# A change to a kernel

A Trainium2 kernel in raw Bass. Each change is traced through the code before it is run; then its result is given, and at the end why.

## The inputs

From the reference program:

~~~python
D_MODEL = 1024
BATCH = 1
SEQ = 512
DEPTH = 2
GRID_W = 64
CTX_LEN = 256
EPS = 1e-6
FOURIER_HEADS = 4
FOURIER_HEAD_DIM = D_MODEL // 8
FOURIER_WIDTH = FOURIER_HEADS * FOURIER_HEAD_DIM
HEAD_DIM = 64
N_Q_HEADS = (D_MODEL // 2) // HEAD_DIM
N_KV_HEADS = 2
GQA_GROUP = N_Q_HEADS // N_KV_HEADS
ATTN_WIDTH = N_Q_HEADS * HEAD_DIM
KV_WIDTH = N_KV_HEADS * HEAD_DIM
Q_END = FOURIER_WIDTH + ATTN_WIDTH
IN_WIDTH = Q_END + 2 * KV_WIDTH
MIX_WIDTH = FOURIER_WIDTH + ATTN_WIDTH
WINDOW = 128
BLOCK = 128
ROPE_THETA = 10000.0
POOL_WINDOWS = (2, 4, 8, 16)
POOL_GROUP = D_MODEL // len(POOL_WINDOWS)
FFN_HIDDEN = ((-(-8 * D_MODEL // 3)) + 255) // 256 * 256
N_EVEN = (DEPTH + 1) // 2
N_ODD = DEPTH // 2
DEPTH_2 = 1
MEM_LEN = 256
NSA_HEADS = 8
NSA_KV_HEADS = 2
NSA_GROUP = NSA_HEADS // NSA_KV_HEADS
SB_HEADS = 8
MIX_WIDTH_2 = (NSA_HEADS + SB_HEADS) * HEAD_DIM
CMP_LEN = 32
CMP_STRIDE = 16
CMP_HIDDEN = 256
SEL_BLOCK = 64
SEL_TOPK = 16
WINDOW_2 = 512
Q_BLOCK = 128
def setup_inputs(seed=0):
    out = dict(first_inputs(seed))
    for name, value in second_inputs(seed + 1).items():
        if name != "x":
            out[name + "_2"] = value
    return out
def setup_inputs(seed=0):
    import zlib
    import numpy as np
    out = dict(_drawn_inputs(seed))
    spreads = {}
    factors = {'ctx': 3.263,
     'norm_mix_g': 3.261,
     'attn_sink': 64.0,
     'nsa_q_norm_2': 8.0,
     'nsa_kc_norm_2': 8.0,
     'nsa_ks_norm_2': 8.0,
     'nsa_kw_norm_2': 8.0,
     'cmp_pos_k_2': 8.0,
     'cmp_pos_v_2': 3.285,
     'mem_x_norm_2': 8.0,
     'mem_kv_norm_2': 8.0,
     'mem_q_norm_2': 8.0,
     'mem_k_norm_2': 8.0,
     'ffn2_norm_2': 3.237}
    for name, (base, spread) in spreads.items():
        noise = np.random.default_rng([zlib.crc32(name.encode()), seed]).standard_normal(out[name].shape)
        drawn = base * np.exp(spread * noise) if base else spread * noise
        out[name] = __import__('jax').numpy.asarray(drawn.astype(out[name].dtype))
    for name, factor in factors.items():
        out[name] = (out[name] * factor).astype(out[name].dtype)
    return out
~~~

## The kernel

This version passes the check below. Parts that the changes do not touch are left out, as marked.

~~~python
from contextlib import ExitStack
import numpy as np
import concourse.bass as bass
from concourse import mybir
ALU = mybir.AluOpType
ACT = mybir.ActivationFunctionType
AXX = mybir.AxisListType.X
F32 = mybir.dt.float32
F32R = mybir.dt.float32r
BF16 = mybir.dt.bfloat16
I32 = mybir.dt.int32
P = 128
T = 512
NC = 8
# ... lines 15 to 17 left out
LC = 256
NCMP = 31
# ... lines 20 to 50 left out
    def up(self, *keys):
        return self._raise(1, keys)
# ... lines 53 to 59 left out
        self.kc, self.cols = src.shape[1], src.shape[2]
def weight_units(A):
# ... lines 62 to 64 left out
    def ada(kind, layer, j, k):
# ... lines 66 to 76 left out
    for _ in range(5):
# ... lines 78 to 113 left out
class Job:
    def __init__(self, name, n, heads, width, at, scores, masks, values, group):
        self.name, self.n, self.par, self.heads, self.width, self.at = name, n, n % 2, heads, width, at
        self.scores, self.masks, self.values = scores, masks, values
        self.groups = [values[b:b + group] for b in range(0, len(values), group)]
        self.sink = self.gate = self.valid = None
        self.first = self.last = True
    def banks(self, g):
        return range(self.at(g) // 512, (self.at(g) + self.width - 1) // 512 + 1)
def program(nc, A, out, tables):
    ctx = ExitStack()
    with ctx:
        def signal(name):
            return Signal(ctx.enter_context(nc.semaphore(name)), tables.setdefault(name, {}))
        MM, ST, SC, PT, AO = (signal(n) for n in ("pe_product", "pe_statistic", "pe_scores", "pe_turned", "pe_attended"))
        WHI, AX, AE, EX, AF = (signal(n) for n in ("act_weight_hi", "act_split", "act_copied", "act_exp", "act_function"))
        WLO, VX, VE, VS, VA, VF = (signal(n) for n in ("dve_weight_lo", "dve_split", "dve_copied", "dve_softmax",
                                                       "dve_modulation", "dve_result"))
# ... lines 132 to 134 left out
        LAND = {n: signal("landed_" + n) for n in ("consts", "mem", "x", "ctx", "masks", "b1", "kTs", "kcTs", "icnt", "b2", "w2c",
                                                   "sel", "pos", "ksT", "kwT", "out")}
        def sb(name, shape, dt=F32, stack=ctx):
            return stack.enter_context(nc.sbuf_tensor(name, shape, dt))
        def sbr(name, shape, dt=F32):
            return ctx.enter_context(nc.sbuf_tensor(name, shape, dt, side="right"))
        ps = ctx.enter_context(nc.psum_tensor("ps", [P, 8 * 512], F32))
        pb = [ps[:, i * 512:(i + 1) * 512] for i in range(8)]
        xh = sb("xh", [P, NC, T], F32R)
        xl = sb("xl", [P, NC, T], F32R)
# ... lines 145 to 148 left out
        acc = sbr("acc", [P, 1024])
# ... lines 150 to 152 left out
        ada = [sbr("ada0", [P, 48]), sbr("ada1", [P, 48])]
# ... lines 154 to 158 left out
        tmp = [sbr(f"tmp{i}", [P, 512]) for i in range(4)]
        ssum = sbr("ssum", [P, 512])
        sm = sbr("sm", [P, 2, 16])
        hs = sbr("hs", [P, 4, 8])
        dum = sbr("dum", [P, 1])
        first = ExitStack()
        mh = sb("mh", [P, NC, LC], F32R, first)
        ml = sb("ml", [P, NC, LC], F32R, first)
        part = ExitStack()
        fb = [sb(f"fb{n}", [P, 2, 1024], F32, part) for n in range(6)]
        ctT = sb("ctT", [P, NC, LC], F32, part)
        mmT = sb("mmT", [P, NC, LC], F32, part)
# ... lines 171 to 177 stand in the diff
        qT = sb("qT", [P, 4, T], F32, part)
        kT = sb("kT", [P, T], F32, part)
        kTs = sb("kTs", [P, T], F32, part)
        kcT = sb("kcT", [P, LC], F32, part)
        kcTs = sb("kcTs", [P, LC], F32, part)
# ... lines 183 to 193 stand in the diff
            if f == 2:
                xp = sb("xp", [P, NC, T + 16], F32, part)
                sa = sb("sa", [P, 2, T + 16], F32, part)
                icnt = sb("icnt", [P, 4, 2, 8], F32, part)
                part.close()
            hidden[f] = sb(f"hh{f}", [P, NF, T], F32R, part), sb(f"hl{f}", [P, NF, T], F32R, part)
            part.close()
        second = ExitStack()
        w2c = acc[:, 0:512].rearrange("p (z c n) -> p z c n", z=2, c=2)
        b2c = acc[:, 512:1024]
# ... lines 204 to 219 left out
        part = ExitStack()
# ... lines 221 to 227 left out
        part.close()
        part = ExitStack()
        pr2 = sb("pr2", [P, 2, 4, T], F32, part)
        pt2 = sb("pt2", [P, 2, 4 * T], F32, part)
        part.close()
        second.close()
        part = ExitStack()
# ... lines 235 to 239 left out
        part.close()
        ss2, rsx = acc[:, 0:512], acc[:, 512:1024]
# ... lines 242 to 245 left out
        def v_(name, c=0, w=1):
            return vec[:, VEC[name][0] + c:VEC[name][0] + c + w]
        def k_(name):
            return cst[:, CST[name]:CST[name] + 1]
        def b_(name, w=128, o=0):
            return bcs[:, BCS[name] + o:BCS[name] + o + w]
        def b1(name, w=128, o=0):
            return b1c[:, B1C[name] + o:B1C[name] + o + w]
# ... lines 254 to 259 left out
        chunks = [u.tag[:2] for u in units if u.kind == "ada" and u.tag[2] == 3]
        before = {c: chunks[i - 1] for i, c in enumerate(chunks) if i}
        finish = {}
        for i, u in enumerate(units):
            if u.kind == "ada" and u.tag[2] == 3 and i > of[("out", 0)]:
                finish[max(w for w in worder if w < i)] = u.tag[:2]
        def halves(u):
            s, n = place[u] % 2, units[u].kc * units[u].cols
            return [w[s][:, 0:n].rearrange("p (k n) -> p k n", k=units[u].kc) for w in (wh, wl)]
        at = {"act": 0, "dve": 0}
        def act_weights(e, u):
            while at["act"] < len(worder) and worder[at["act"]] <= u:
                k, i = at["act"], worder[at["act"]]
                n = units[i].kc * units[i].cols
# ... lines 274 to 276 left out
                e.copy(wh[k % 2][:, 0:n], raw[i % 2][:, 0:n]).then_inc(*WHI.up(i))
                at["act"] += 1
        def dve_units(e, u):
            while at["dve"] <= u:
                i = at["dve"]
                at["dve"] += 1
                r = raw[i % 2]
                if units[i].kind == "w":
                    n, s = units[i].kc * units[i].cols, place[i] % 2
                    e.wait_ge(*WHI[i])
                    e.tensor_tensor(wl[s][:, 0:n], r[:, 0:n], wh[s][:, 0:n].bitcast(F32), ALU.subtract).then_inc(*WLO.up(i))
                elif units[i].kind == "ada":
                    layer, j, k = units[i].tag
                    e.wait_ge(*RAW[i % 2][i])
                    for kk in range(2):
                        w = r[:, kk * 1024:(kk + 1) * 1024]
                        col = sc[:, 2 * k + kk, 0:1]
                        if 2 * k + kk == 0:
                            if (layer, j) in before:
                                e.wait_ge(*MM[("ada", *before[layer, j])])
                            e.wait_ge(*AF["silu c"])
                            e.tensor_scalar(acc[:, :], w, col, None, ALU.mult).then_inc(*VA.up((i, kk)))
                        else:
                            e.wait_ge(*VA[(i, 0) if kk else (i - 1 if units[i - 1].kind == "ada" else i - 2, 1)])
                            e.scalar_tensor_tensor(out=acc[:, :], in0=w, scalar=col, in1=acc[:, :], op0=ALU.mult,
                                                   op1=ALU.add).then_inc(*VA.up((i, kk), *([i, ("sum", layer, j, k)] if kk else [])))
        def next_w(u):
            return worder[min(place[u] + 1, len(worder) - 1)]
        def act_ahead(e, u):
# ... lines 306 to 319 stand in the diff
                c = finish[u]
                if before[c] != (0, 3):
                    e.wait_ge(*VA[("m", *before[c])])
                pe_modulation(e, *c)
        def dve_finish(e, u):
            if u in finish:
                dve_modulation(e, *finish[u])
        def mm3(e, dst, ah, al, bh, bl, start, stop):
            e.matmul(dst, ah, bh, start=start, stop=False)
            e.matmul(dst, ah, bl, start=False, stop=False)
            return e.matmul(dst, al, bh, start=False, stop=stop)
        def split_ready(e, stage, k):
            e.wait_ge(*VX[stage, k])
        def pe_proj(e, bank, u, col, src_h, src_l, stage=None, nk=NC, k0=0, start=True, stop=True, n=T):
            hi, lo = halves(u)
            for k in range(nk):
                if stage is not None:
                    split_ready(e, stage, k0 + k)
                m = mm3(e, pb[bank][:, 0:n], hi[:, k, col:col + P], lo[:, k, col:col + P], src_h[:, k0 + k, 0:n],
# ... lines 339 to 349 left out
        def pe_proj_tok(e, bank, u, c0, cols, src_h, src_l, tb):
            hi, lo = halves(u)
            s = slice(tb * P, (tb + 1) * P)
            for k in range(NC):
                m = mm3(e, pb[bank][:, 0:cols], src_h[:, k, s], src_l[:, k, s], hi[:, k, c0:c0 + cols], lo[:, k, c0:c0 + cols],
                        k == 0, k == NC - 1)
            return m
        def pe_sums(e, key, src, heads, n):
            nb, ind = (n + P - 1) // P, cst[:, 256:384:64] if heads == 2 else k_("one")
# ... lines 359 to 361 left out
            m.then_inc(*ST.up(("sums", key)))
        def act_root(e, key, i, heads, n, mean):
            nb = (n + P - 1) // P
            w = P if nb > 1 else n
            e.wait_ge(*ST["sums", key])
# ... lines 367 to 374 left out
        def pe_spread(e, key, i, heads, n, bank, sq=None, o=0):
# ... lines 376 to 379 left out
            m.then_inc(*ST.up(("spread", key)))
# ... lines 381 to 399 left out
        def act_norm(e, key, dh, n, shift):
            for c in range(NC):
# ... lines 402 to 406 left out
                m.then_inc(*AX.up((key, c)))
        def dve_norm(e, key, src, n, factor, shift, dh, dl, bank):
            def scaled(c):
                if c > 2:
                    e.wait_ge(*VX[key, c - 3])
                e.scalar_tensor_tensor(out=tmp[c % 3][:, 0:n], in0=src[:, c, 0:n], scalar=factor(c), in1=pb[bank][:, 0:n],
                                       op0=ALU.mult, op1=ALU.mult).then_inc(*VF.up(("scaled", key, c)))
            e.wait_ge(*ST["spread", key])
            scaled(0)
            for c in range(NC):
                if c < NC - 1:
                    scaled(c + 1)
                e.wait_ge(*AX[key, c])
# ... lines 420 to 424 left out
                m.then_inc(*VX.up((key, c)))
# ... lines 426 to 436 left out
        def dve_head_scaled(e, key, src, gain, n):
            e.wait_ge(*ST["spread", key])
# ... lines 439 to 443 left out
        def pe_rope(e, key, rot, src, n=T):
            e.matmul(pb[5][:, 0:n], rot, src, start=True, stop=True).then_inc(*ST.up(("rot", key)))
        def dve_rope(e, key, i, src, cos, sin, scale, n=T):
            e.wait_ge(*ST["rot", key])
            e.scalar_tensor_tensor(out=tmp[i][:, 0:n], in0=pb[5][:, 0:n], scalar=scale, in1=sin, op0=ALU.mult,
                                   op1=ALU.mult).then_inc(*VF.up(("rotated", key)))
# ... lines 450 to 455 left out
        def score_groups(J):
            return [(J.k0 + i, J.groups[i]) for i in range(len(J.groups))]
        def turned(J, k):
            return (VE if k % 2 else AE)[J.name, "turn", k]
# ... lines 460 to 524 left out
        def pe_turn(e, J, banks=(4, 5, 7)):
            e.wait_ge(*VS[J.name, "diagonal", J.n])
            for k, group in score_groups(J):
                if k >= len(banks):
                    e.wait_ge(*turned(J, k - len(banks)))
                bank = pb[banks[k % len(banks)]]
                for b, (col, w, v) in enumerate(group):
                    for g in range(J.heads):
                        o = (b * J.heads + g) * P
                        m = e.matmul(bank[0:w, o:o + P], prs[J.name][:, J.par, g, col:col + w], diagonal(J)[:, g],
                                     start=True, stop=True, skip_group_check=True)
                m.then_inc(*PT.up((J.name, k), *([(J.name, "of", J.n)] if k == J.k0 + len(J.groups) - 1 else [])))
# ... lines 537 to 544 left out
        def act_turn(e, J, banks=(4, 5, 7)):
            for i, (k, src, dst) in enumerate(turn_parts(J, 0, banks)):
                e.wait_ge(*PT[J.name, k])
                if i == 0 and J.n > 1:
                    e.wait_ge(*AO[J.name, J.n - 2])
                e.copy(dst, src).then_inc(*AE.up((J.name, "turn", k)))
        def dve_turn(e, J, banks=(4, 5, 7)):
            for i, (k, src, dst) in enumerate(turn_parts(J, 1, banks)):
                e.wait_ge(*PT[J.name, k])
                if i == 0 and J.n > 1:
                    e.wait_ge(*AO[J.name, J.n - 2])
                e.tensor_copy(dst, src).then_inc(*VE.up((J.name, "turn", k)))
        def pe_attend(e, J):
            i = 0
            for k, group in score_groups(J):
                e.wait_ge(*turned(J, k))
# ... lines 561 to 568 left out
        def act_put(e, dst, src, *keys):
            e.copy(dst, src).then_inc(*AX.up(*keys))
        def dve_put(e, dst, src, high, *keys):
            e.tensor_tensor(dst, src, high.bitcast(F32), ALU.subtract).then_inc(*VX.up(*keys))
# ... lines 573 to 590 left out
        def act_split_x(e, key, c, gain):
            e.activation(xh[:, c, :], xT[:, c, :], ACT.Identity, scale=gain).then_inc(*AX.up((key, c)))
        def dve_split_x(e, key, c, gain):
            e.wait_ge(*AX[key, c])
            e.scalar_tensor_tensor(out=xl[:, c, :], in0=xT[:, c, :], scalar=gain, in1=xh[:, c, :].bitcast(F32), op0=ALU.mult,
                                   op1=ALU.subtract).then_inc(*VX.up((key, c)))
        def sp_unit(e, i):
            u = units[i]
            if i > 1:
                if units[i - 2].kind == "w":
                    e.wait_ge(*WLO[i - 2])
                elif units[i - 2].kind == "ada":
                    e.wait_ge(*VA[i - 2])
                else:
                    e.wait_ge(*MM["first", i - 2 + 4])
# ... lines 606 to 628 left out
        def pool_prologue(e):
            e.memset(scp[:, :, :, :], 0.0).then_inc(*GP.up("zero"))
            e.wait_ge(*MM["first", 5])
            e.dma_start(b1c[:, :], A["b1c"]).then_inc(*LAND["b1"].landed("b1"))
        def act_prologue(e):
# ... lines 634 to 645 left out
            for c in range(2):
                e.wait_ge(*MM["km", c])
                e.copy(kmT[:, c, :], pb[c][:, 0:LC]).then_inc(*AE.up(("km", c)))
# ... lines 649 to 652 left out
            for tb in range(2):
                e.wait_ge(*MM["vm", tb])
                e.copy(vm[:, tb, :], pb[2 - tb][:, 0:256]).then_inc(*AE.up(("vm", tb)))
# ... lines 656 to 662 left out
        def dve_prologue(e):
# ... lines 664 to 681 left out
            e.wait_ge(*MM["first", 5])
            e.tensor_copy(ssum[0:8, :], pb[4][0:8, :]).then_inc(*VF.up("first rows"))
            e.wait_ge(*MM["first turned"])
            for z, dst in ((0, ada[0]), (1, adac)):
                e.tensor_tensor(dst[:, 0:16].rearrange("p (q c) -> p q c", q=4),
                                pb[4][:, 0:32].rearrange("p (c q z) -> p z q c", c=4, z=2)[:, z],
                                v_("ab0", 0, 16).rearrange("p (q c) -> p q c", q=4), ALU.add).then_inc(*VF.up(("first", z)))
            e.wait_ge(*VF["first", 0])
            dve_factors(e, 0, "gm0", ada[0], 1, "x")
            e.wait_ge(*VF["first", 1])
# ... lines 692 to 696 left out
            e.wait_ge(*VX["x", 7])
            dve_norm(e, "ctx", ctT, LC, lambda c: cf[:, 8 + c:9 + c], lambda c: adac[:, c:c + 1], mh, ml, 3)
        def pe_first(e, n):
# ... lines 700 to 710 left out
            m.then_inc(*MM.up(("first", n)))
        def pe_prologue(e):
# ... lines 713 to 745 left out
            e.wait_ge(*VF["first rows"])
            for c in range(4):
                m = e.transpose(pb[4][:, c * 8:(c + 1) * 8], ssum[0:8, c * P:(c + 1) * P], cst[0:8, 0:8])
            m.then_inc(*MM.up("first turned"))
        def pe_mix_in(e):
            for n in range(4):
# ... lines 752 to 756 left out
                for cc in range(2):
# ... lines 758 to 760 left out
                    if c > 3:
                        e.wait_ge(*AE["in", c - 4])
                    pe_proj(e, c % 4, u, cc * P, xh, xl).then_inc(*MM.up(("in", c), *([("w", u)] if cc else [])))
                    if c > 4:
                        e.wait_ge(*AE["in", c - 1])
                        if c == 5:
                            e.wait_ge(*LAND["b1"]["b1"])
                        else:
                            e.wait_ge(*VF["rotated", ("q", c - 6)])
                        pe_rope(e, ("q", c - 5), b1("rot"), qT[:, c - 5, :])
            u = of["in", 4]
            e.wait_ge(*WLO[u])
            pe_proj(e, 0, u, 0, xh, xl).then_inc(*MM.up(("in", "k")))
            e.wait_ge(*AE["in", 7])
            e.wait_ge(*VF["rotated", ("q", 2)])
            pe_rope(e, ("q", 3), b1("rot"), qT[:, 3, :])
            pe_proj(e, 1, u, 0, mh, ml, "ctx", n=LC).then_inc(*MM.up(("in", "kc")))
            e.wait_ge(*AE["in", "k"])
            e.wait_ge(*VF["rotated", ("q", 3)])
            pe_rope(e, "k", b1("rot"), kT[:, :])
            pe_proj(e, 3, u, P, xh, xl).then_inc(*MM.up(("in", "v")))
            pe_proj(e, 4, u, P, mh, ml, n=LC).then_inc(*MM.up(("in", "vc"), ("w", u)))
        def act_mix_in(e):
            for n in range(4):
# ... lines 785 to 787 left out
                for cc in range(2):
                    c = 2 * n + cc
                    e.wait_ge(*MM["in", c])
                    e.copy(fT[:, c, :] if c < 4 else qT[:, c - 4, :], pb[c % 4]).then_inc(*AE.up(("in", c)))
            for key, dst, src in (("k", kT[:, :], pb[0]), ("kc", kcT[:, :], pb[1][:, 0:LC]),
                                  ("v", tmp[0][:, :], pb[3]), ("vc", tmp[1][:, 0:LC], pb[4][:, 0:LC])):
                e.wait_ge(*MM["in", key])
                e.copy(dst, src).then_inc(*AE.up(("in", key)))
        def dve_mix_in(e):
            for n in range(1, 4):
                dve_ahead(e, of["in", n])
                if n > 1:
                    for c in ((0,) if n == 2 else (1, 2)):
                        dve_rope(e, ("q", c), 2 + c % 2, qT[:, c, :], b1("cos", T), b1("sin", T), 0.125)
            dve_rope(e, ("q", 3), 3, qT[:, 3, :], b1("cos", T), b1("sin", T), 0.125)
            dve_rope(e, "k", 2, kT[:, :], b1("cos", T), b1("sin", T), 1.0)
        def pool_mix_in(e):
            e.wait_ge(*VF["rope", "k"])
            e.dma_start(kTs[0:64], kT[64:128]).then_inc(*LAND["kTs"].landed("low"))
            e.dma_start(kTs[64:128], kT[0:64]).then_inc(*LAND["kTs"].landed("kTs"))
            e.wait_ge(*AE["in", "kc"])
            e.dma_start(kcTs[0:64], kcT[64:128]).then_inc(*LAND["kcTs"].landed("low"))
            e.dma_start(kcTs[64:128], kcT[0:64]).then_inc(*LAND["kcTs"].landed("kcTs"))
        def act_values(e, key, src, n, dst):
            full = dst.rearrange("p t (j a d) -> p (t j) a d", j=2, a=2)
            e.wait_ge(*ST["turned", key])
            e.copy(full, src[:, 0:n].rearrange("p (t d) -> p t d", d=64).unsqueeze(2).broadcast_to([P, n // 64, 2, 64])).then_inc(
                *AE.up(("values", key)))
        def pe_values(e, key, src, n, bank):
# ... lines 817 to 882 stand in the diff
                nb = [b for b in (i - 1, i, i + 1) if 0 <= b < 4]
                m = len(nb)
                for j in range(2):
                    for h2 in range(2):
                        def scores(g, i=i, j=j, h2=h2, nb=nb, m=m):
                            h = 4 * j + 2 * h2 + g
                            r = slice((h % 2) * 64, (h % 2) * 64 + 64)
                            kk, kc = (kT, kcT) if h % 2 == j else (kTs, kcTs)
                            q = qT[r, h // 2, i * P:(i + 1) * P]
                            return [(q, kk[r, b * P:(b + 1) * P], n * P, P) for n, b in enumerate(nb)] + \
                                [(q, kc[r, :], m * P, LC)]
                        masks = [(n * P, P, b_("prev") if b < i else b_("diag")) for n, b in enumerate(nb) if b != i]
                        values = [(n * P, P, vt[:, b, j * P:(j + 1) * P]) for n, b in enumerate(nb)] + \
                            [((m + n) * P, P, vct[:, n, j * P:(j + 1) * P]) for n in range(2)]
                        J = Job("first", len(jobs), 2, m * P + LC, lambda g, m=m: g * 1024 + 512 - m * P, scores, masks,
                                values, 2)
                        J.sink, J.k0, J.i, J.c = v_("sink", 4 * j + 2 * h2, 2), k, i, 4 + 2 * j + h2
                        k += len(J.groups)
# ... lines 901 to 934 stand in the diff
                    for g in range(2):
                        r = slice(g * 64, g * 64 + 64)
                        act_put(e, xh[r, J.c, J.i * P:(J.i + 1) * P], pb[6][r, 0:P], ("first", J.n, g))
                if s == 13:
                    act_weights(e, of["out", 0])
        def dve_first_attention(e):
            n = len(first_)
            for s in range(n + 2):
# ... lines 943 to 951 stand in the diff
                        r = slice(g * 64, g * 64 + 64)
                        cols = slice(J.i * P, (J.i + 1) * P)
# ... lines 954 to 964 stand in the diff
            for n in range(4):
                u = of[name, n]
                e.wait_ge(*WLO[u])
                for cc in range(2):
                    c = 2 * n + cc
                    if c > 1:
                        e.wait_ge(*VF[name, "residual", c - 2])
                    pe_proj(e, c % 2, u, cc * P, xh, xl, stage if c == 0 else None).then_inc(
                        *MM.up((name, "out", c), *([("w", u)] if cc else [])))
                pe_finish(e, u)
# ... lines 975 to 997 left out
        def pe_ffn(e, f, stage):
            for g in range(NF // 2):
                u = of[f, 1, g]
                e.wait_ge(*WLO[u])
                if g == 0:
                    if f > 2:
                        e.wait_ge(*VF[2 if f == 3 else "mo", "residual", 5])
                    pe_proj2(e, (0, 1), u, xh, xl, stage, [(f, 0), (f, 1)])
# ... lines 1006 to 1010 left out
                else:
                    for cc in range(2):
                        i = 2 * g + cc
                        e.wait_ge(*gate_read(f, i - 2))
                        pe_proj(e, cc, u, cc * P, xh, xl).then_inc(*MM.up((f, i), *([("w", u)] if cc else [])))
# ... lines 1016 to 1018 left out
                for cc in range(2):
# ... lines 1020 to 1022 left out
                    pe_proj(e, 2 + cc, u, cc * P, xh, xl).then_inc(*MM.up((f, "up", i), *([("w", u)] if cc else [])))
# ... lines 1024 to 1050 left out
        def act_gate(e, f, i):
            t = tmp[i % 2][:, :]
            if f < 3:
                e.wait_ge(*MM[f, i])
                if i > 1:
                    e.wait_ge(*VX[f, i - 2])
# ... lines 1057 to 1060 left out
        def act_ffn(e, f, each):
            for g in range(NF // 2):
# ... lines 1063 to 1074 left out
                for i in (2 * g, 2 * g + 1):
                    e.wait_ge(*VF["up", f, i])
                    e.copy(hidden[f][0][:, i, :], tmp[i % 2][:, :]).then_inc(*AX.up((f, i)))
# ... lines 1078 to 1085 left out
        def dve_gate(e, f, i):
            e.wait_ge(*MM[f, i])
            if i > 1:
                e.wait_ge(*VX[f, i - 2])
            e.tensor_tensor(tmp[i % 2][:, :], pb[i % 2], rsx, ALU.mult).then_inc(*VF.up(("gate", f, i)))
        def dve_ffn(e, f, coef, each):
            for g in range(NF // 2):
# ... lines 1093 to 1106 left out
                if g == 0 and f == 4:
                    e.wait_ge(*ST["spread", "memory"])
# ... lines 1109 to 1113 left out
                for cc in range(2):
# ... lines 1115 to 1121 left out
                    e.tensor_tensor(t, pb[2 + cc], t, ALU.mult).then_inc(*VF.up(("up", f, i)))
                    e.wait_ge(*AX[f, i])
# ... lines 1124 to 1142 left out
        def pe_pool(e):
            e.wait_ge(*VA["m", 1, 5])
# ... lines 1145 to 1148 left out
            for c in range(NC):
# ... lines 1150 to 1152 left out
                for k in range(2):
                    if c % 2 == 0:
                        e.wait_ge(*VX["pooled", 2 * g + k])
# ... lines 1156 to 1158 left out
        def act_pool(e):
            def shifted(c):
                e.wait_ge(*VF["normed", "pool", c])
                e.activation(xp[:, c, 8:T + 8], tmp[c % 2][:, :], ACT.Identity, bias=ada[1][:, c:c + 1]).then_inc(
# ... lines 1163 to 1174 left out
            for c in range(NC):
# ... lines 1176 to 1178 left out
                e.copy(xh[:, c, :], tmp[2 + c % 2][:, :]).then_inc(*AX.up(("pooled", c)))
# ... lines 1180 to 1184 left out
        def dve_pool(e):
            e.wait_ge(*VA["m", 1, 2])
            dve_factors(e, 24, "gm1", ada[1], 1, 1)
            e.tensor_tensor(cf[:, 40:48], ada[1][:, 16:24], v_("pscale", 0, 8), ALU.mult).then_inc(*VF.up("pool gains"))
            dve_inverse(e, 1, 0, 1, T)
            def normed(c):
                if c == 0:
                    e.wait_ge(*ST["spread", 1])
# ... lines 1193 to 1225 left out
            def low(c):
                e.wait_ge(*AX["pooled", c])
# ... lines 1228 to 1246 left out
            e.tensor_tensor(ssum[:, :], ssum[:, :], acc[:, 512:1024], ALU.add).then_inc(*VF.up(("square", "pool", 7)))
# ... lines 1248 to 1259 left out
        def act_both(e, c):
# ... lines 1261 to 1264 left out
            e.activation(dst, xT[:, c, :], ACT.Square, scale=v_("fin", c)).then_inc(*AF.up(("ss2", c)))
# ... lines 1266 to 1273 left out
        def pe_both_sums(e):
# ... lines 1275 to 1278 left out
            m.then_inc(*ST.up("both sums"))
        def act_both_root(e):
            h, h2 = hs[:, 2, 0:4], hs[:, 2, 4:8]
            e.wait_ge(*ST["both sums"])
            e.activation(h, pb[7][:, 0:4], ACT.Sqrt, bias=k_("eps"), scale=1.0 / D).then_inc(*AF.up("root first"))
            e.wait_ge(*VF["second mean"])
            e.activation(h2, h2, ACT.Sqrt, bias=k_("eps")).then_inc(*AF.up("root second"))
        def dve_both_inverse(e):
            h, h2 = hs[:, 2, 0:4], hs[:, 2, 4:8]
            e.wait_ge(*AF["root first"])
            e.reciprocal(h, h).then_inc(*VF.up("inverse first"))
            e.wait_ge(*VF["inverse first"])
# ... lines 1291 to 1302 left out
        def dve_both_spread(e):
            e.wait_ge(*ST["spread", "second"])
            e.tensor_copy(rsx, pb[6]).then_inc(*VF.up("both roots"))
            e.wait_ge(*ST["spread", "first"])
# ... lines 1307 to 1319 left out
        def pe_rope2(e, key, before_, src, n=T, normed=None):
            e.wait_ge(*VF["normed", normed or key])
            if before_ is not None:
                e.wait_ge(*VF["rotated", before_])
            pe_rope(e, key, b2("rot"), src, n)
        def pe_cmp(e, z, k):
# ... lines 1326 to 1328 left out
            if k == 0:
                e.wait_ge(*VX["blocks", z])
# ... lines 1331 to 1334 left out
        def pe_cmp_turn(e, z):
# ... lines 1336 to 1339 left out
            m.then_inc(*ST.up(("turned", "hid", z)))
        def pe_w_in(e):
# ... lines 1342 to 1349 left out
            pe_proj(e, 2, u, 0, xh, xl).then_inc(*MM.up(("in2", "q2")))
# ... lines 1351 to 1353 left out
            pe_proj(e, 0, u, P, xh, xl).then_inc(*MM.up(("in2", "q3"), ("w", u)))
            e.wait_ge(*AF["sin", 1])
            for z, src, bank in ((0, ang, 4), (1, nf, 3)):
                for b in range(4):
                    m = e.matmul(pb[bank][:, b * P:(b + 1) * P], sel[rows33, b * P:(b + 1) * P], src, start=True, stop=True)
                m.then_inc(*ST.up(("angles", z)))
# ... lines 1360 to 1370 left out
            pe_proj(e, 0, u, 0, xh, xl).then_inc(*MM.up(("in2", "kc raw")))
            pe_head(e, "q2", None, 3, 0)
            pe_head_sums(e, "q3", "q2", 1)
            pe_proj(e, 1, u, P, xh, xl).then_inc(*MM.up(("in2", "vc raw"), ("w", u)))
# ... lines 1375 to 1379 left out
            pe_proj(e, 0, u, 0, xh, xl).then_inc(*MM.up(("in2", "ks")))
            pe_rope2(e, "q3", "q2", q2[:, 3, :])
            pe_proj(e, 2, u, P, xh, xl).then_inc(*MM.up(("in2", "vs"), ("w", u)))
            pe_head_sums(e, "ks", "q3", 0)
            e.wait_ge(*AE["angles", 1])
# ... lines 1385 to 1388 left out
            pe_proj(e, 1, u, 0, xh, xl).then_inc(*MM.up(("in2", "kw"), ("w", u)))
            pe_head(e, "ks", None, 1, 0)
            e.wait_ge(*VE["scaled", "vs"])
# ... lines 1392 to 1395 left out
            pe_proj(e, 2, u, 0, xh, xl).then_inc(*MM.up(("in2", "vw")))
# ... lines 1397 to 1404 left out
            e.wait_ge(*VE["scaled", "vw"])
            e.wait_ge(*AE["values", "vs"])
            pe_values(e, "vw", tmp[0], T, 4)
            e.wait_ge(*AE["hid", 0])
# ... lines 1409 to 1411 left out
            m.then_inc(*MM.up(("in2", "kc")))
            pe_cmp(e, 1, 0)
            n = 2 * NCMP
            for y in range(2):
                u = of["sq", y]
                e.wait_ge(*WLO[u])
                for cc in range(2):
                    c = 2 * y + cc
                    e.wait_ge(*(VE["scaled", "gates"], AE["kc"], VE["sq", 0], VE["sq", 1])[c])
                    pe_proj(e, cc, u, cc * P, xh, xl).then_inc(*MM.up(("in2", "sq", c), *([("w", u)] if cc else [])))
                    if c == 0:
# ... lines 1423 to 1425 left out
                        m.then_inc(*ST.up(("turned", "gates")))
# ... lines 1427 to 1435 left out
                else:
                    e.wait_ge(*AE["hid", 1])
                    e.wait_ge(*VE["sq", 3])
# ... lines 1439 to 1442 left out
                    m.then_inc(*MM.up(("in2", "vc")))
        def pe_stick_in(e, p):
            if p < 8:
                y, tb = p // 4, p % 4
# ... lines 1447 to 1449 left out
                if p:
                    e.wait_ge(*AE["sv", ((p - 1) // 4, (p - 1) % 4)])
# ... lines 1452 to 1678 left out
        def nsa_jobs():
            jobs, k = [], 0
            for i in range(4):
                for j in range(2):
                    for br in range(3):
# ... lines 1684 to 1691 left out
                        if br:
                            v, masks = v2s if br == 1 else v2w, [(i * P, P, b_("diag"))]
                            values = [(b * P, P, v[:, b, j * P:(j + 1) * P]) for b in range(i + 1)]
                        else:
                            values, masks = [(0, NCMP, vcC[0:NCMP, j * P:(j + 1) * P])], [(0, NCMP, b_("cmp", NCMP, 32 * i))]
# ... lines 1697 to 1825 left out
        def act_second_attention(e):
            for s in range(NN + 8 + 2):
# ... lines 1828 to 1837 left out
                if s < 8:
                    y, tb = s // 4, s % 4
# ... lines 1840 to 2022 left out
        def _(e):
# ... lines 2024 to 2030 left out
        def _(e):
# ... lines 2032 to 2039 left out
        def _(e):
# ... lines 2041 to 2064 left out
        def _(e):
# ... lines 2066 to 2090 left out
        def _(e):
# ... lines 2092 to 2109 left out
    for _ in range(n - 1):
# ... lines 2111 to 2117 left out
def constants():
# ... lines 2119 to 2140 left out
    b1 = np.zeros((P, NB1C), f)
# ... lines 2142 to 2156 left out
    cn, sn = np.cos(w) / np.sqrt(T), -np.sin(w) / np.sqrt(T)
# ... lines 2158 to 2208 left out
    for _ in range(2):
# ... lines 2210 to 2216 left out
~~~

## The check

Each version is built for the chip and then run in the instruction-level simulator with its race detector on. The run must end, and the outputs must be finite and agree with the reference within bounds. A version can fail by a data race, a semaphore race, a deadlock, NaN or inf, wrong values, a read of memory that it has not written, or a refusal by the build. The simulator fills memory that was never written with NaN and refuses most reads of bytes that still belong to an earlier tile.

## Change 1, to the kernel above

~~~diff
--- before.py
+++ after.py
@@ -171,7 +171,11 @@
         bst = sb("bst", [P, NBCS], F32, part)
         scp = sb("scp", [P, 4, 8, 8], F32, part)
         part.close()
+        first.close()
         part = ExitStack()
+        pt = sb("pt", [P, 2, 1280], F32, part)
+        ab1 = sb("ab1", [P, 4, 256], F32, part)
+        sb("gap", [P, 512], F32, part)
         b1c = sb("b1c", [P, NB1C], F32, part)
         fab = sb("fab", [P, 3072], F32, part)
         fT = fab[:, 0:2048].rearrange("p (c t) -> p c t", c=4)
@@ -183,11 +187,8 @@
         vt = sb("vt", [P, 4, 256], F32, part)
         vct = sb("vct", [P, 2, 256], F32, part)
         pr = sb("pr", [P, 2, 2, 640], F32, part)
-        pt = fab[:, 0:2560].rearrange("p (a b) -> p a b", a=2)
-        ab = [fab[:, 2048:3072].rearrange("p (c t) -> p c t", c=4),
-              pr[:, :, :, :].rearrange("p a b c -> p (a b c)")[:, 0:1024].rearrange("p (t c) -> p t c", t=4)]
+        ab = [fab[:, 2048:3072].rearrange("p (c t) -> p c t", c=4), ab1]
         part.close()
-        first.close()
         hidden = {}
         for f in (1, 2, 3, 4):
             part = ExitStack()
@@ -306,14 +307,14 @@
             act_weights(e, next_w(u) if next_w(u) - u <= 3 else u)
         def dve_ahead(e, u):
             dve_units(e, next_w(u) if next_w(u) - u <= 3 else u)
-        def pe_modulation(e, layer, j):
+        def pe_modulation(e, layer, j, bank=pb[7]):
             e.wait_ge(*VA["sum", layer, j, 3])
             for c in range(8):
-                m = e.matmul(pb[7][:, c:c + 1], acc[:, c * P:(c + 1) * P], k_("one"), start=True, stop=True)
+                m = e.matmul(bank[:, c:c + 1], acc[:, c * P:(c + 1) * P], k_("one"), start=True, stop=True)
             m.then_inc(*MM.up(("ada", layer, j)))
-        def dve_modulation(e, layer, j):
+        def dve_modulation(e, layer, j, bank=pb[7]):
             e.wait_ge(*MM["ada", layer, j])
-            e.tensor_tensor(ada[layer][:, j * 8:j * 8 + 8], pb[7][:, 0:8], v_("ab1" if layer else "ab0", j * 8, 8),
+            e.tensor_tensor(ada[layer][:, j * 8:j * 8 + 8], bank[:, 0:8], v_("ab1" if layer else "ab0", j * 8, 8),
                             ALU.add).then_inc(*VA.up(("m", layer, j)))
         def pe_finish(e, u):
             if u in finish:
@@ -817,66 +818,69 @@
             for b in range(n // P):
                 m = e.transpose(pb[bank][:, b * P:(b + 1) * P], src[:, b * P:(b + 1) * P], ident)
             m.then_inc(*ST.up(("turned", key)))
-        def pe_over_dims(e, c):
+        def dims_bank(c, tb):
+            return pb[5 + tb % 2][:, 0:256] if c < 2 else pb[6][:, 256:512]
+        def dims_copied(c, tb):
+            return (AE if tb % 2 else VE)["dims", c, tb]
+        def pe_over_dims(e, c, tb):
+            if c == 0 and tb == 0:
+                e.wait_ge(*VF["rotated", "k"])
+            elif c > 2 or c == 2 and tb:
+                e.wait_ge(*dims_copied(*((c, tb - 1) if tb else (c - 1, 3))))
+            elif c < 2 and (c or tb > 1):
+                e.wait_ge(*dims_copied(*((c, tb - 2) if tb > 1 else (c - 1, tb + 2))))
+            e.matmul(dims_bank(c, tb), fT[:, c, tb * P:(tb + 1) * P], b1("cd", 256), start=True, stop=True).then_inc(
+                *ST.up(("dims", c, tb)))
+        def pe_over_tokens(e, c, tb):
+            if c and tb == 0:
+                e.wait_ge(*VX["mix", c - 1])
+            e.wait_ge(*dims_copied(c, tb))
+            for z, tab in ((0, "cn"), (1, "sn")):
+                m = e.matmul(pb[7], ab[c % 2][:, tb, z * P:(z + 1) * P], b1(tab, T, tb * T), start=tb == 0 and z == 0,
+                             stop=tb == 3 and z == 1)
+            if tb == 3:
+                m.then_inc(*MM.up(("fourier", c)))
+        def pe_fourier(e):
             for tb in range(4):
-                if c == 0 and tb == 0:
-                    e.wait_ge(*VF["rotated", "k"])
-                elif c or tb > 1:
-                    p = (c, tb - 2) if tb > 1 else (c - 1, tb + 2)
-                    e.wait_ge(*(AE if tb % 2 else VE)["dims", *p])
-                e.matmul(pb[5 + tb % 2][:, 0:256], fT[:, c, tb * P:(tb + 1) * P], b1("cd", 256), start=True,
-                         stop=True).then_inc(*ST.up(("dims", c, tb)))
-        def pe_fourier(e):
-            pe_over_dims(e, 0)
+                pe_over_dims(e, 0, tb)
             e.wait_ge(*AE["in", "v"])
             pe_values(e, "v", tmp[0], T, 2)
             e.wait_ge(*AE["in", "vc"])
-            pe_values(e, "vc", tmp[1], LC, 7)
-            for c in range(4):
-                if c < 3:
-                    pe_over_dims(e, c + 1)
-                if c == 1:
-                    e.wait_ge(*AE["values", "vc"])
-                    pe_modulation(e, 0, 2)
-                if c > 1:
-                    e.wait_ge(*VX["mix", c - 2])
-                for tb in range(4):
-                    e.wait_ge(*(AE if tb % 2 else VE)["dims", c, tb])
-                    for z, tab in ((0, "cn"), (1, "sn")):
-                        m = e.matmul(pb[c % 2], ab[c % 2][:, tb, z * P:(z + 1) * P], b1(tab, T, tb * T),
-                                     start=tb == 0 and z == 0, stop=tb == 3 and z == 1)
-                m.then_inc(*MM.up(("fourier", c)))
-        def act_over_dims(e, c):
+            pe_values(e, "vc", tmp[1], LC, 3)
+            for tb in range(4):
+                pe_over_dims(e, 1, tb)
+            for tb in range(4):
+                pe_over_tokens(e, 0, tb)
+        def copy_dims(e, c, tb):
+            e.wait_ge(*ST["dims", c, tb])
+            if c > 1 and tb < 2:
+                e.wait_ge(*MM["fourier", c - 2])
+        def act_over_dims(e, c, tb):
+            copy_dims(e, c, tb)
+            e.copy(ab[c % 2][:, tb, :], dims_bank(c, tb)).then_inc(*AE.up(("dims", c, tb)))
+        def act_fourier_put(e, c):
+            e.wait_ge(*MM["fourier", c])
+            act_put(e, xh[:, c, :], pb[7], ("mix", c))
+        def act_fourier(e):
             for tb in (1, 3):
-                e.wait_ge(*ST["dims", c, tb])
-                if c > 1 and tb == 1:
-                    e.wait_ge(*MM["fourier", c - 2])
-                e.copy(ab[c % 2][:, tb, :], pb[5 + tb % 2][:, 0:256]).then_inc(*AE.up(("dims", c, tb)))
-        def act_fourier(e):
-            act_over_dims(e, 0)
+                act_over_dims(e, 0, tb)
             act_values(e, "v", pb[2], T, vt)
-            act_values(e, "vc", pb[7], LC, vct)
-            for c in range(4):
-                if c < 3:
-                    act_over_dims(e, c + 1)
-                e.wait_ge(*MM["fourier", c])
-                act_put(e, xh[:, c, :], pb[c % 2], ("mix", c))
-        def dve_over_dims(e, c):
-            for tb in (0, 2):
-                e.wait_ge(*ST["dims", c, tb])
-                if c > 1 and tb == 0:
-                    e.wait_ge(*MM["fourier", c - 2])
-                e.tensor_copy(ab[c % 2][:, tb, :], pb[5 + tb % 2][:, 0:256]).then_inc(*VE.up(("dims", c, tb)))
+            act_values(e, "vc", pb[3], LC, vct)
+            for tb in (1, 3):
+                act_over_dims(e, 1, tb)
+            act_fourier_put(e, 0)
+        def dve_over_dims(e, c, tb):
+            copy_dims(e, c, tb)
+            e.tensor_copy(ab[c % 2][:, tb, :], dims_bank(c, tb)).then_inc(*VE.up(("dims", c, tb)))
+        def dve_fourier_put(e, c):
+            e.wait_ge(*AX["mix", c])
+            dve_put(e, xl[:, c, :], pb[7], xh[:, c, :], ("mix", c))
         def dve_fourier(e):
-            dve_over_dims(e, 0)
-            for c in range(4):
-                if c < 3:
-                    dve_over_dims(e, c + 1)
-                if c == 1:
-                    dve_modulation(e, 0, 2)
-                dve_units(e, 12 + c)
-                e.wait_ge(*AX["mix", c])
-                dve_put(e, xl[:, c, :], pb[c % 2], xh[:, c, :], ("mix", c))
+            for c in range(2):
+                for tb in (0, 2):
+                    dve_over_dims(e, c, tb)
+            dve_units(e, 12)
+            dve_fourier_put(e, 0)
         def first_jobs():
             jobs, k = [], 0
             for i in range(4):
@@ -901,34 +905,44 @@
                         jobs.append(J)
             return jobs
         first_ = first_jobs()
+        modulations = {0: 2, 10: 3}
+        spare = pb[1][:, 256:512]
         def pe_first_attention(e):
             n = len(first_)
             e.wait_ge(*LAND["kTs"]["kTs"])
             e.wait_ge(*LAND["kcTs"]["kcTs"])
-            e.wait_ge(*VX["mix", 3])
+            e.wait_ge(*AE["values", "vc"])
             for s in range(n + 2):
                 if s < n:
                     pe_scores(e, first_[s])
-                if s == 8:
-                    e.wait_ge(*VA["m", 0, 3])
+                if s < 12:
+                    c, tb = 1 + s // 4, s % 4
+                    if c < 3:
+                        if s == 0:
+                            e.wait_ge(*AE["dims", 1, 3])
+                        pe_over_dims(e, c + 1, tb)
+                    pe_over_tokens(e, c, tb)
+                if s in modulations:
+                    pe_modulation(e, 0, modulations[s], spare)
                 if 0 < s <= n:
-                    pe_turn(e, first_[s - 1])
+                    pe_turn(e, first_[s - 1], (4, 5))
                 if s > 1:
                     if s > 2:
                         e.wait_ge(*VX["first", s - 3, 1])
                     pe_attend(e, first_[s - 2])
-                if s == 7:
-                    J = first_[s - 1]
-                    k = max(k for k, _ in score_groups(J) if k % 3 == 2)
-                    e.wait_ge(*turned(J, k))
-                    pe_modulation(e, 0, 3)
         def act_first_attention(e):
             n = len(first_)
             for s in range(n + 2):
                 if s < n:
                     act_exp(e, first_[s])
                 if 0 < s <= n:
-                    act_turn(e, first_[s - 1])
+                    act_turn(e, first_[s - 1], (4, 5))
+                if s < 12:
+                    c, tb = 1 + s // 4, s % 4
+                    if c < 3 and tb % 2:
+                        act_over_dims(e, c + 1, tb)
+                    if tb == 3:
+                        act_fourier_put(e, c)
                 if s > 1:
                     J = first_[s - 2]
                     e.wait_ge(*AO["first", J.n])
@@ -943,9 +957,15 @@
                 if s < n:
                     dve_max(e, first_[s])
                 if 0 < s <= n:
-                    dve_turn(e, first_[s - 1])
+                    dve_turn(e, first_[s - 1], (4, 5))
                 if s < n:
                     dve_scale(e, first_[s])
+                if s < 12:
+                    c, tb = 1 + s // 4, s % 4
+                    if c < 3 and tb % 2 == 0:
+                        dve_over_dims(e, c + 1, tb)
+                    if tb == 3:
+                        dve_fourier_put(e, c)
                 if s > 1:
                     J = first_[s - 2]
                     for g in range(2):
@@ -954,11 +974,10 @@
                         e.wait_ge(*AX["first", J.n, g])
                         dve_put(e, xl[r, J.c, cols], pb[6][r, 0:P], xh[r, J.c, cols], ("first", J.n, g),
                                 *([("mix", J.c)] if g and J.i == 3 else []))
-                if s == 2:
-                    dve_units(e, 16)
-                if s == 7:
-                    dve_modulation(e, 0, 3)
-                    dve_units(e, 17)
+                if s in modulations:
+                    dve_modulation(e, 0, modulations[s], spare)
+                if s in (1, 4, 6, 8, 12):
+                    dve_units(e, {1: 13, 4: 14, 6: 15, 8: 16, 12: 17}[s])
                 if s == 13:
                     dve_units(e, of["out", 0])
         def pe_mix_out(e, name, stage):
~~~

### Trace

1. Hunks in order.
- H1: `first.close()` moves ahead of the second `part`; new SBUF tensors `pt` [P,2,1280], `ab1` [P,4,256], `gap` [P,512] are placed before `b1c`.
- H2: the aliases of `pt` on `fab` and `ab[1]` on `pr` are removed.
- H3: `pe_modulation` and `dve_modulation` take a bank.
- H4: `dims_bank` is `pb[6][:, 256:512]` for c ≥ 2; Fourier accumulation moves to `pb[7]`; "vc" values move to bank 3; only c = 0 finishes before attention.
- H5: `spare = pb[1][:, 256:512]`; PE interleaves Fourier c = 1..3 in s < 12; turns use banks (4, 5); modulations at s = 0 and 10.
- H6, H7: DVE interleaves the same work, as ACT does in H5; `dve_units` is rescheduled.

2. SBUF placement. `mh` and `ml` held 2 × 8 × 256 × 4 = 16384 bytes. New: `pt` 10240 + `ab1` 4096 + `gap` 2048 = 16384. So `b1c` and everything after it keep their addresses. `pt` covers `mh` and the first 2048 bytes of `ml`; `ab1` covers `ml` bytes 2048..6144.
- The last reader of `mh`/`ml` is the `("in", "vc")` projection.
- The first `ab1` write is the dims copy c = 1, behind `ST["dims", 1, tb]`, whose matmul is issued after that projection. The Trainium skill, "TensorE: Matmul & The Clock Gate", states that matmuls end in program order. `pt` writes wait on `PT`, later still. The reuse is ordered.
- `hidden` was already allocated after `first.close()`, so it stays where it was.

3. "vc" values into bank 3. ACT's copy of `pb[3]` is `("in", "v")`, and PE waits `AE["in", "v"]` earlier in `pe_fourier`. The write comes after the read.

4. Score banks. `at(g) = g*1024 + 512 - m*128`, width `m*128 + 256`. For m = 2: g0 256..768, g1 1280..1792. For m = 3: g0 128..768, g1 1152..1792. Banks 0 to 3 are used, bank 1 in columns 0..256 only.
- Bank 3 (read by `act_values` "vc") and bank 2 ("v", earlier on ACT) are closed by `e.wait_ge(*AE["values", "vc"])`.
- The removed `VX["mix", 3]` guarded banks 0 and 1 as Fourier accumulators, which they no longer are.

5. Bank 7. `pe_over_tokens(c, 0)` for c ≥ 1 waits `VX["mix", c-1]`, which follows `AX["mix", c-1]`; both readers are done. The group stays open over four steps, and inside attention the printed lines put no other writer in bank 7 (turn banks are (4, 5), modulation uses `spare`). ACT then DVE read it in turn through `AX["mix", c]`.

6. Turn banks (4, 5). Dims c = 1 used banks 5 and 6. PE waits `AE["dims", 1, 3]` at s = 0 (bank 6 reader) and `dims_copied(1, 0)`; bank 5's last reader is DVE's (1, 2) copy. The first `pe_turn` at s = 1 waits `VS[..., "diagonal", 0]`, produced by DVE after that copy in its stream. `turned(J, k-2)` guards bank reuse, with parity selecting engine and bank alike.

7. `xh` overwrite. `act_fourier_put` writes `xh[:, c]` after `MM["fourier", c]`, behind all input projections on PE. Ordered.

8. Bank 6, shared. Dims c ≥ 2 write columns 256..512; attention results are read from `pb[6][r, 0:P]`. The Trainium skill, "PSUM — Partial Sum Buffer", states that two engines on one bank and quadrant at once collide, even at disjoint columns and even read against read. Can that happen?
- PE step s: scores(s), dims(c+1, tb), tokens, turn(s-1), wait `VX["first", s-3, 1]`, attend(s-2).
- ACT step s: exp(s), turn(s-1), dims copy, wait `AO`, put(s-2) from `pb[6]`.
- DVE step s: max(s), turn, scale(s), dims copy, put(s-2) from `pb[6]`.
- Trip s = 3: PE writes dims (2, 3) to bank 6 after `dims_copied(2, 2)`, DVE's copy in its step 2. DVE's `dve_put` of job 0 comes after that copy in step 2, and ACT's `act_put` of job 0 follows attend(0), the end of PE step 2.
- `VX["first", 0, 1]` is waited for only after the dims matmul in step 3. Between attend(0) and the dims matmul stands only `pe_scores(3)`. Its lines are left out. Its score banks need exp(2) finished, which precedes the put in ACT's step 2; no printed line ties it to the put.
- So the PE write on all 128 partitions of bank 6 is unordered with ACT's and DVE's reads of job 0 in the same bank.
- The same holds for s = 4..7 with jobs 1..4.

9. Bank 6, second pairing. At s = 2, DVE's copy (2, 2) reads columns 256..512 after `ST["dims", 2, 2]`. PE's attend(0) follows `pe_over_tokens(1, 2)`, which waits on (1, 2), not (2, 2). It waits `turned(J, k)` for job 0, done in step 1. Nothing printed orders attend(0)'s write after that copy. At s = 3, ACT's copy (2, 3) and DVE's late put(0) may also both read the bank.

10. Bank 1, shared. At s = 0, `pe_modulation` writes `spare[:, 0:8]`, columns 768..776, after waiting only `VA["sum", 0, 2, 3]`. `dve_max(0)` and `act_exp(0)` read g0 scores at 256..768, which reach into bank 1. `dve_units(e, 12)` ends before DVE's step 0, so if that sum is complete by then PE is free to write bank 1 while max or exp reads it. The unit numbering is left out.
- `dve_modulation` reads `spare` at the end of DVE step 0, after `dve_scale(0)`. `pe_scores(1)` needs exp(0) done and then writes bank 1 with no printed wait on `VA["m", 0, 2]`.
- Data survive: `start=True` clears bits only, and each score matmul group precedes the modulation on PE. The fault is a conflict, not a byte overlap.

11. Deadlock. PE s = 4 waits `VX["mix", 1]`: DVE step 3, after `AX["mix", 1]`, ACT step 3, after `MM["fourier", 1]`, PE step 3. ACT's turn(2) in step 3 needs PE turn(2), after tokens (1, 3), which needs only prologue copies. Copy (3, 0) waits `MM["fourier", 1]`, met in step 3. Modulation at s = 10 needs units up to 16, done at DVE s = 8; `acc` reuse waits `MM["ada", before]`, met at s = 0. No cycle appears in the printed lines.

12. Weighing. No byte-level race, deadlock or space fault was found. The unordered same-bank accesses stand: bank 1 at s = 0 is met first, bank 6 from s = 2 follows, and both lack an ordering in the printed lines. They touch disjoint columns, so the verdict depends on the check guarding by bank, and the unseen `pe_scores` could close part of them. The forecast is a PSUM bank conflict reported as a data race.

Verdict before the run: it fails with a data race (chance of passing: 36 in 100).

### Result

The version failed with a data race.

~~~text
PsumBankConflict: PSUM bank conflict (core 0): PE WRITE(ps) and the earlier DVE READ(ps) both use PSUM bank 1, partitions 0-31, and nothing orders them: the earlier instruction is DVE instruction #120 and engine PE is only synchronized with DVE instructions through #119.
Prior Instruction I-3081 : DVE TensorReduce wait:S[pe_scores]>=1 out=[dt.float32@sm_set:[[32, 128], [1, 1]]] in=[dt.float32@ps_set+256:[[4096, 128], [1, 512]]] op=AluOpType.max axis=AxisListType.X  update:S[dve_softmax]++1
Current Instruction I-6499 :  PE Matmult wait:S[dve_modulation]>=8 out=[dt.float32@ps_set+768:[[4096, 128], [1, 1]]] in=[dt.float32@cst_set+385:[[390, 128], [1, 1]], dt.float32@acc_set:[[1024, 128], [1, 128]]] start_tensor_calc=True stop_tensor_calc=True tile_size=(128, 128) tile_position=(0, 0) 
~~~

## Trying a fix

Step 10 found it: DVE TensorReduce I-3081, `dve_max(0)` at ps+256, and PE Matmult I-6499 at ps+768, `spare`, share bank 1 unordered. The modulation must follow max and exp, and the next scores its DVE read. Steps 8 and 9 hold for bank 6, mended likewise.

~~~diff
--- before.py
+++ after.py
@@ -914,6 +914,10 @@
             e.wait_ge(*AE["values", "vc"])
             for s in range(n + 2):
+                if s - 1 in modulations:
+                    e.wait_ge(*VA["m", 0, modulations[s - 1]])
                 if s < n:
                     pe_scores(e, first_[s])
+                if s > 2:
+                    e.wait_ge(*VX["first", s - 3, 1])
                 if s < 12:
                     c, tb = 1 + s // 4, s % 4
@@ -923,11 +927,12 @@
                         pe_over_dims(e, c + 1, tb)
                     pe_over_tokens(e, c, tb)
-                if s in modulations:
-                    pe_modulation(e, 0, modulations[s], spare)
                 if 0 < s <= n:
                     pe_turn(e, first_[s - 1], (4, 5))
+                if s in modulations:
+                    e.wait_ge(*VS["first", "diagonal", s])
+                    pe_modulation(e, 0, modulations[s], spare)
                 if s > 1:
-                    if s > 2:
-                        e.wait_ge(*VX["first", s - 3, 1])
+                    if s < 8:
+                        e.wait_ge(*dims_copied(c + 1, tb))
                     pe_attend(e, first_[s - 2])
         def act_first_attention(e):
~~~

The diagonal follows max and exp, likely, since `pe_turn` reads the probabilities behind that wait; `VA["m", ...]` closes the modulation's read before new scores. Bank 6 alternates between dims and attention, each write behind the other's readers. The new risk is deadlock: at s = 10 the diagonal needs `dve_turn(9)`, so the modulation now stands after `pe_turn`. No cycle shows; left-out lines may still hide another conflict. Chance of passing: 80 in 100.

The patched version passed the check.

The run confirms that the waits and the move satisfy the check together; none was tested alone, and the patched version was not run on a chip. The patch cures the fault. It gives up overlap: `pe_scores` waits for the modulation's read at s = 1 and 11, attend at s = 2 to 7 for the dims copy. For s ≥ 8 the earlier `VX["first", s - 3, 1]` is more order than bank 6 needs. Bank 7 after `VX["mix", 3]` could perhaps take chunk 3. The forecast's claim on scores, "the diagonal follows max and exp", is likely: their lines are left out.

## Why change 1 failed

The Trainium skill, "PSUM — Partial Sum Buffer", gives the rule: two engines on one bank and quadrant at once collide even at disjoint columns, raising `PSUM_COLLISION` with wrong reads. A chip would be harmed whenever the two overlap (not run).

The original kernel wrote its modulations to `pb[7]`, after `AE["values", "vc"]` for chunk 2 and after `turned(J, k)` for chunk 3, and no score columns lie in that bank.

The trace in hindsight. Step 10 decided it, and step 12 ranked it first. The message settles two doubts: the check guards by bank, not by column, and the sum's wait did not order PE after the max. The bank 6 conflicts of steps 8 and 9 were not reached before the patched version closed them, so no run shows them reported. Step 10's "Data survive" holds for the stored bytes and the written-bits only: by the same page, a read that collides on a chip mostly returns wrong values. Steps 6, 8, 10 and 11 leaned on left-out lines: the producer of `VS[..., "diagonal", 0]`, the waits of `pe_scores`, and the unit numbering. Step 9's last pairing is doubtful and also rests on left-out lines: ACT's copy (2, 3) follows `act_exp` of job 3, and if that waits for `dve_max` of job 3, which DVE runs after its put of job 0, the two reads of bank 6 are ordered. For that pairing the fix's "Steps 8 and 9 hold" is not shown.

To carry over. When a change places a matmul output in unused columns of a PSUM bank, list every ACT and DVE access to that bank in the same 32-partition quadrants, including reads that span into it from the bank below, and find a wait that orders each against the write; disjoint columns give no protection.
